# A change to a kernel

A Trainium2 kernel in raw Bass. Each change is traced through the code before it is run; then its result is given, and at the end why.

## The inputs

From the reference program:

~~~python
D_MODEL = 1024
BATCH = 1
SEQ = 512
DEPTH = 4
N_MIXERS = 4
EPS = 1e-6
D_FF = 2816
FFN_CONV = 3
D_RNN = 1280
LRU_BLOCKS = 10
LRU_BLK = D_RNN // LRU_BLOCKS
LRU_CONV = 4
LRU_C = 8.0
D_INNER = 2 * D_MODEL
SSD_HEAD_DIM = 64
SSD_HEADS = D_INNER // SSD_HEAD_DIM
SSD_GROUPS = 4
SSD_HPG = SSD_HEADS // SSD_GROUPS
SSD_STATE = 128
SSD_CONV = 4
SSD_CHUNK = 128
SSD_GN = SSD_GROUPS * SSD_STATE
SSD_CONV_DIM = D_INNER + 2 * SSD_GN
SSD_IN = D_INNER + SSD_CONV_DIM + SSD_HEADS
SWA_HEAD_DIM = 64
SWA_Q_HEADS = D_MODEL // SWA_HEAD_DIM
SWA_KV_HEADS = 4
SWA_GQA = SWA_Q_HEADS // SWA_KV_HEADS
SWA_IN = (SWA_Q_HEADS + 2 * SWA_KV_HEADS) * SWA_HEAD_DIM
WINDOW = 128
SWA_BLOCK = 128
ROPE_THETA = 500000.0
ROT_DIM = SWA_HEAD_DIM // 4
HGRN_EXPAND = 128
HGRN_HEADS = D_MODEL // HGRN_EXPAND
HGRN_DK = HGRN_EXPAND
HGRN_DV = D_MODEL // HGRN_HEADS
HGRN_FD = HGRN_HEADS * HGRN_DK
HGRN_IN = 2 * HGRN_FD + 2 * D_MODEL
HGRN_CHUNK = 64
N_LRU = (DEPTH + 3) // 4
~~~

The reference program's inputs, by name, type and shape:

~~~text
x: float32 [1, 512, 1024]
mix_norm: float32 [4, 1024]
ffn_norm: float32 [4, 1024]
ffn_w_up: float32 [4, 1024, 5632]
ffn_conv_w: float32 [4, 3, 5632]
ffn_conv_b: float32 [4, 5632]
ffn_w_down: float32 [4, 2816, 1024]
lru_w_in: float32 [1, 1024, 2560]
lru_conv_w: float32 [1, 4, 1280]
lru_conv_b: float32 [1, 1280]
lru_w_gate: float32 [1, 10, 128, 256]
lru_b_gate: float32 [1, 10, 256]
lru_lambda: float32 [1, 1280]
lru_w_out: float32 [1, 1280, 1024]
ssd_w_in: float32 [1, 1024, 5152]
ssd_conv_w: float32 [1, 4, 3072]
ssd_conv_b: float32 [1, 3072]
ssd_dt_bias: float32 [1, 32]
ssd_a_log: float32 [1, 32]
ssd_d: float32 [1, 32]
ssd_norm: float32 [1, 2048]
ssd_w_out: float32 [1, 2048, 1024]
swa_w_in: float32 [1, 1024, 1536]
swa_q_norm: float32 [1, 64]
swa_k_norm: float32 [1, 64]
swa_sinks: float32 [1, 16]
swa_w_out: float32 [1, 1024, 1024]
hgrn_w_in: float32 [1, 1024, 4096]
hgrn_norm: float32 [1, 128]
hgrn_w_out: float32 [1, 1024, 1024]
hgrn_lower_bounds: float32 [4, 1024]
~~~

## The kernel

This version passes the check below. Parts that the changes do not touch are left out, as marked.

~~~python
from contextlib import ExitStack
import numpy as np
import concourse.bass as bass
from concourse import mybir
ALU = mybir.AluOpType
ACT = mybir.ActivationFunctionType
AX = mybir.AxisListType
F32 = mybir.dt.float32
BF16 = mybir.dt.bfloat16
F32R = mybir.dt.float32r
I32 = mybir.dt.int32
P = 128
S = 512
D = 1024
DT = D // P
DEPTH = 4
EPS = 1e-6
FF_T = 2816 // P
LRU_T = 1280 // P
LRU_C = 8.0
SSD_T = 2048 // P
SSD_G = 4
SSD_TG = SSD_T // SSD_G
# ... lines 24 to 26 left out
HG_H = 8
RING = 4
PANEL = DT * P
PIECE = 2 * P
# ... lines 31 to 40 stand in the diff
def out_words(job):
    words = {out_panel(job, o, i): (k1 - k0) * P for o in range(DT) for i, (k0, k1) in enumerate(OUT_PARTS[job])}
    return [words[i] for i in range(len(words))]
MIXER_IN = (("lru", 2 * LRU_T), ("ssd", 1 + 10 * SSD_G), ("swa", 12), ("hgrn", 4 * HG_H))
# ... lines 45 to 50 left out
PARAMS = {}
def _columns():
    at = 0
# ... lines 54 to 66 left out
def _constants():
    at = 0
# ... lines 69 to 75 left out
class Core:
    def __init__(self, nc, ctx, dram):
# ... lines 78 to 83 left out
        self.w1 = sb("w_big", [P, RING, PANEL], F32R)
        self.w2 = sb("w_rest", [P, RING, PANEL], BF16)
        self.x1 = sb("x_big", [P, DT, S], F32R)
        self.x2 = sb("x_rest", [P, DT, S], BF16)
        self.rstd = sb("rstd", [P, S])
        self.factor = sb("inner_factor", [P, S])
        self.sq = sb("x_sq", [P, 2, S])
        self.sqsum = sb("x_sqsum", [P, S])
        self.par = sb("params", [P, NPARAM])
        self.shifted_gain = sb("shifted_gain", [P, 2 * DEPTH * DT])
        self.con = sb("consts", [P, NCONST])
        base = self._at
        self.y1 = sb("y_big", [P, SSD_T, S], F32R)
        self.y2 = sb("y_rest", [P, SSD_T, S], BF16)
        self.arena_at = self._at
# ... lines 99 to 106 stand in the diff
        self.ffn_raw = sb("ffn_raw", [P, 2, 2, S + 2])
        self.ffn_silu = sb("ffn_silu_out", [P, 2, S])
        self.ps = ctx.enter_context(nc.psum_tensor("psum", [P, 8, S], F32))
        self._sems = {}
        self.rounded, self.pads = 0, 0
        self.panel0, self.tile0, self.bank0, self.count, p, t, bank = {}, {}, {}, {}, 0, 0, 0
        for name, sizes in ORDER:
            tiles = DT if name in OUT_PARTS else len(sizes)
            if name == "swa_out":
                bank = 2
            self.panel0[name], self.tile0[name], self.bank0[name] = p, t, bank
            self.count[name] = len(sizes)
            p, t, bank = p + len(sizes), t + tiles, (bank + tiles) % 4
    def sb(self, name, shape, dt=F32):
        size = int(np.prod(shape[1:])) * (2 if dt == BF16 else 4)
# ... lines 122 to 129 stand in the diff
        return self._sems[name]
    def p(self, name, i=0):
        a, n = PARAMS[name]
        assert i < n if isinstance(i, int) else True
        return self.par[:, bass.ds(i + a, 1)]
# ... lines 135 to 139 left out
    def bank(self, job, i):
        return (self.bank0[job] + i) % 4
    def free(self, job, i):
        return self.tile0[job] + i + 1
    def evicted(self, job, i):
        return 4 + self.tile0[job] + i + 1
    def split(self, job, i):
        return self.panel0[job] + i + 1
    def used(self, job, i):
        return self.panel0[job] + i + 1
def weights_sync(sp, k, n):
# ... lines 151 to 156 stand in the diff
        n = k.rounded
        slot, lo, words = n % RING, PANEL // 2 if n == 0 else 0, PANELS[n][2]
        if n >= RING:
            act.wait_ge(k.s("panel_used"), n - RING + 1)
        act.wait_ge(k.s(f"panel_landed{slot}"), 16 * (n // RING + 1))
        act.activation(k.w1[:, slot, lo:words], k.w[:, slot, lo:words], ACT.Copy, scale=(SHIFT - 1) / SHIFT
                       ).then_inc(k.s("panel_big"), 1)
        k.rounded += 1
def round_ahead(act, k, job, i):
    round_until(act, k, k.panel0[job] + i + RING)
def weights_gpsimd(pool, k, n):
    slot, lo, words = n % RING, PANEL // 2 if n == 0 else 0, PANELS[n][2]
    pool.wait_ge(k.s("panel_big"), n + 2)
    for at in range(lo, words, PIECE):
# ... lines 171 to 188 stand in the diff
                   ).then_inc(k.s("panel_big"), 1)
def first_rest(dve, k):
    half = PANEL // 2
# ... lines 192 to 200 stand in the diff
    for q in range(k0, k1):
        if fresh is not None:
            pe.wait_ge(k.s("x_hi"), DT * fresh + q + 1)
        pe.matmul(out, k.w1[:, slot, q * m:(q + 1) * m], k.x1[:, q, :], start=q == 0, stop=False)
def in_rest(pe, k, job, i, k0=0, k1=DT, m=P, fresh=None, bank=None):
    slot = k.slot(job, i)
    out = k.ps[0:m, k.bank(job, i) if bank is None else bank, :]
    for q in range(k0, k1):
        if fresh is not None:
            pe.wait_ge(k.s("x_split"), DT * fresh + q + 1)
        mm = pe.matmul(out, k.w2[:, slot, q * m:(q + 1) * m], k.x2[:, q, :], start=False, stop=q == DT - 1)
    if k1 == DT:
        mm.then_inc(k.s("panel_used"), 1)
def in_tile(pe, k, job, i, k0=0, k1=DT, m=P, fresh=None, bank=None):
    in_big(pe, k, job, i, k0, k1, m, fresh, bank)
    pe.wait_ge(k.s("panel_split"), k.split(job, i))
    in_rest(pe, k, job, i, k0, k1, m, fresh, bank)
def in_begin(pe, k, job, i):
    pe.wait_ge(k.s("panel_big"), k.split(job, i) + 1)
    pe.wait_ge(k.s("banks_free"), k.free(job, i))
def out_steps(pe, k, job, o, k0, k1, y1, y2):
    out, kt = k.ps[:, k.bank(job, o), :], OUT_PARTS[job][-1][1]
    for part, (p0, p1) in enumerate(OUT_PARTS[job]):
# ... lines 224 to 241 left out
def gain(k, c, o, n=1):
    a = PARAMS["ffn_norm" if c % 2 else "mix_norm"][0] + DT * (c // 2) + o
    return k.par[:, a:a + n]
# ... lines 245 to 249 left out
def residual_scalar(act, k, c, job):
    for o in range(DT):
        at = DT * c + o
        if job is not None:
            last = out_panel(job, o, len(OUT_PARTS[job]) - 1)
            round_ahead(act, k, job, last - 1)
            act.wait_ge(k.s("banks_free"), k.evicted(job, o))
# ... lines 257 to 262 stand in the diff
            act.wait_ge(k.s("x_split"), DT * c + o - 1)
        act.activation(k.ps[:, 5 + o % 2, :], k.x[:, o, :], ACT.Identity, scale=gain(k, c, o)
                       ).then_inc(k.s("x_scaled"), 1)
        if o >= 3:
            act.wait_ge(k.s("sq_summed"), (DT - 1) * c + o - 2)
        act.activation(k.sq[:, o % 2, :] if o else k.ps[:, 7, :], k.x[:, o, :], ACT.Square
                       ).then_inc(k.s("x_squared"), 1)
# ... lines 270 to 284 stand in the diff
        return
    dve.wait_ge(k.s("x_squared"), DT * c + o + 1)
    if o > 1:
        dve.wait_ge(k.s("sq_summed"), (DT - 1) * c + o - 1)
    dve.tensor_tensor(k.ps[:, 7, :] if o < DT - 1 else k.sqsum[:, :], k.sq[:, o % 2, :], k.ps[:, 7, :], ALU.add
                      ).then_inc(k.s("sq_summed"), 1)
def split_x(dve, k, c, o):
    dve.wait_ge(k.s("x_hi"), DT * c + o + 1)
# ... lines 293 to 309 stand in the diff
        add_to_residual(dve, k, job, o)
        if c is not None:
            split_x(dve, k, c, o)
            sum_squares(dve, k, c, o)
def add_to_residual(dve, k, job, o):
    dve.wait_ge(k.s("panel_used"), k.used(job, out_panel(job, o, len(OUT_PARTS[job]) - 1)))
    x = k.x[:, o, :]
    dve.scalar_tensor_tensor(x, k.ps[:, k.bank(job, o), :], SHIFT, x, ALU.mult, ALU.add
                             ).then_inc(k.s("banks_free"), 1)
def inverse_root(act, k, out, mean, name, n, shift=1.0):
    act.activation(out, mean, ACT.Ln, bias=k.p("eps" if shift == 1.0 else "eps_shifted"), scale=shift ** -2
                   ).then_inc(k.s(name + "_log"), 1)
    act.wait_ge(k.s(name + "_log"), n)
    act.activation(out, out, ACT.Exp, scale=-0.5).then_inc(k.s(name), 1)
# ... lines 324 to 334 left out
def norm_tensor(pe, k, c):
    if c == 0:
        pe.wait_ge(k.s("consts_landed"), 16)
    pe.wait_ge(k.s("sq_summed"), (DT - 1) * (c + 1))
    pe.matmul(k.ps[:, 4, :], k.c("mean"), k.sqsum[:, :], start=True, stop=True
              ).then_inc(k.s("norm_summed"), 1)
class Chain:
    def __init__(self, eng, k, name):
        self.eng, self.k, self.name, self.n = eng, k, name, 0
    def __call__(self, ins):
        self.n += 1
        ins.then_inc(self.k.s(self.name), 1)
        self.eng.wait_ge(self.k.s(self.name), self.n)
class Arena:
    def __init__(self, k, at=0):
        self.k, self.at = k, at
    def take(self, *shape, dt=F32):
        n = int(np.prod(shape))
        words = n if dt != BF16 else (n + 1) // 2
        v = self.k.arena[:, self.at:self.at + words]
        self.at += words
        assert self.at <= self.k.arena.shape[1], self.at
        if dt != F32:
            v = v.bitcast(dt)
        if len(shape) == 1:
            return v
        names = "abcd"[:len(shape)]
        return v.rearrange("p (%s) -> p %s" % (" ".join(names), " ".join(names)),
                           **{n: s for n, s in zip(names, shape)})
# ... lines 364 to 368 left out
    job = f"up{l}"
    for i in range(2 * FF_T):
        in_begin(pe, k, job, i)
        in_tile(pe, k, job, i, fresh=None if i else 2 * l + 1)
        if i == 0:
            norm_tensor(pe, k, 2 * l + 1)
    job, early = f"dn{l}", OUT_EARLY[f"dn{l}"]
# ... lines 376 to 381 left out
def ffn_scalar(act, k, l):
    n, job = FF_T * l, f"up{l}"
    def biased(j, half, out, signal):
        act.wait_ge(k.s("banks_free"), k.evicted(job, up_panel(j, half)))
        act.activation(out, k.ffn_raw[:, j % 2, half, 2:], ACT.Identity,
                       bias=k.p("ffn_conv_b", j + (l * 2 * FF_T + half * FF_T)),
                       scale=k.p("ffn_conv_w", j + ((l * 3 + 2) * 2 * FF_T + half * FF_T))
                       ).then_inc(k.s(signal), 1)
    def high(j):
        act.wait_ge(k.s("ffn_gated"), n + j + 1)
        act.activation(k.g1[:, j, :], k.ps[:, lin_bank(j), :], ACT.Copy, scale=1 / SHIFT
                       ).then_inc(k.s("ffn_hi"), 1)
# ... lines 394 to 410 left out
def ffn_vector(dve, k, l):
# ... lines 412 to 415 left out
        job, i = f"up{l}", up_panel(j, half)
# ... lines 417 to 421 left out
        for tap in (1, 0):
# ... lines 423 to 427 left out
    def gate(j):
        out = k.ps[:, lin_bank(j), :]
        taps(j, 0, out, "ffn_lin_biased", "ffn_lin_tapped")
        dve.wait_ge(k.s("ffn_lin_tapped"), 2 * (n + j + 1))
        dve.wait_ge(k.s("ffn_silu"), n + j + 1)
        dve.tensor_tensor(out, out, k.ffn_silu[:, j % 2, :], ALU.mult).then_inc(k.s("ffn_gated"), 1)
    def rest(j):
        dve.wait_ge(k.s("ffn_hi"), n + j + 1)
        dve.scalar_tensor_tensor(k.g2[:, j, :], k.g1[:, j, :].bitcast(F32), 1 - SHIFT, k.ps[:, lin_bank(j), :],
                                 ALU.mult, ALU.add).then_inc(k.s("g_split"), 1)
    for j in range(FF_T):
# ... lines 439 to 443 left out
        if j:
            rest(j - 1)
    gate(FF_T - 1)
    rest(FF_T - 1)
# ... lines 448 to 457 stand in the diff
    chained(dve.tensor_tensor(z, e, z, ALU.mult))
    chained(dve.tensor_tensor(e, z, z, ALU.mult))
    chained(dve.tensor_scalar(size, e, 1.0 / 17, None, ALU.mult))
    for odd in (15, 13, 11, 9, 7, 5, 3):
        chained(dve.scalar_tensor_tensor(size, size, 1.0 / odd, e, ALU.add, ALU.mult))
    chained(dve.scalar_tensor_tensor(size, size, 1.0, z, ALU.add, ALU.mult))
    chained(dve.scalar_tensor_tensor(out, size, 2.0, out, ALU.mult, ALU.add))
# ... lines 465 to 653 stand in the diff
    def __init__(self, k):
        a = Arena(k)
        self.x = k.y.rearrange("p (g t) s -> p g t s", t=SSD_TG)
# ... lines 657 to 660 left out
        self.raw = a.take(2, S + 3)
# ... lines 662 to 675 left out
        self.dtx, self.size, self.e, self.q = (k.y[:, SSD_TG + n, :] for n in range(4))
# ... lines 677 to 682 left out
SSD_EARLY_ORDER = [(o, q) for o in range(SSD_EARLY) for q in range(SSD_T // 2)]
SSD_EARLY_ORDER += [(o, q) for o in range(SSD_EARLY) for q in range(SSD_T // 2, SSD_EARLY_K)]
def ssd_events():
    ev = [("dt", 0, 0)]
    last = None
    for g in range(SSD_G):
        for i in range(10):
# ... lines 690 to 701 left out
            last = (g, i)
# ... lines 703 to 722 left out
def ssd_tensor(pe, k):
    b = SsdBuffers(k)
    job = "ssd_in"
# ... lines 726 to 728 left out
        in_tile(pe, k, job, 0, m=SSD_ROWS, fresh=2)
# ... lines 730 to 740 left out
            out_steps(pe, k, "ssd_out", o, q, q + 1, k.y1, k.y2)
# ... lines 742 to 758 left out
        pe.wait_ge(k.s("banks_free"), k.evicted(job, ssd_tile(g, 5)))
# ... lines 760 to 786 left out
    def seg(g, r):
# ... lines 788 to 794 left out
        bank = 5 + r % 2
# ... lines 796 to 850 left out
def ssd_scalar(act, k):
# ... lines 852 to 866 left out
    def conv(g, i):
        act.wait_ge(k.s("ssd_raw"), 10 * g + i + 1)
        if i < 6:
            ch = ssd_channel(g, i)
            act.activation(ssd_conv(k, g, i), b.raw[:, i % 2, 3:], ACT.Identity, bias=k.p("ssd_conv_b", ch),
                           scale=k.p("ssd_conv_w", 3 * 24 + ch)).then_inc(k.s("ssd_biased"), 1)
# ... lines 873 to 894 left out
    def out(g, r):
        if r % 2:
# ... lines 897 to 900 left out
            act.activation(k.sq[:, t % 2, :], b.x[:, g, r // 2, :], ACT.Square,
                           scale=mean_scale(SSD_TG * P)).then_inc(k.s("ssd_sq"), 1)
# ... lines 903 to 910 left out
    def early(g, n):
        used = [at for at, (o, q) in enumerate(SSD_EARLY_ORDER) if q in (7, 15) and at < 3 * n]
# ... lines 913 to 919 left out
def ssd_vector(dve, k):
    b = SsdBuffers(k)
    job = "ssd_in"
    R = slice(0, SSD_ROWS)
    pad(dve, k, b.raw[:, :, 0:3])
    norm_vector(dve, k, 2)
    def dt(g, i):
# ... lines 927 to 930 left out
        dve.wait_ge(k.s("panel_used"), k.used(job, 0))
        dve.tensor_tensor(b.dtx[R], k.ps[R, k.bank(job, 0), :], k.rstd[R], ALU.mult
                          ).then_inc(k.s("banks_free"), 1)
        dve.wait_ge(k.s("banks_free"), k.evicted(job, 0))
# ... lines 935 to 941 stand in the diff
        chain(dve.tensor_tensor_scan(b.dtx[R], b.start[R], b.size[R], 0.0, ALU.mult, ALU.add))
        hi, mid = b.e[R].bitcast(BF16)[:, 0:S], b.e[R].bitcast(BF16)[:, S:2 * S]
        chain(dve.tensor_copy(hi, b.dtx[R]))
# ... lines 945 to 949 left out
        dve.tensor_scalar(b.ncs3[R], b.cs3[R], -1.0, None, ALU.mult).then_inc(k.s("ssd_cs"), 1)
# ... lines 951 to 960 left out
    def conv(g, i):
        dve.wait_ge(k.s("panel_used"), k.used(job, ssd_tile(g, i)))
        conv, ci = ssd_conv(k, g, i), 6 * g + i
# ... lines 964 to 971 left out
        for n, tap in enumerate((2, 1, 0)):
# ... lines 973 to 989 left out
    def states(g, part):
        def decay(c):
            dve.wait_ge(k.s("ssd_prev"), 5 * g + 2 * c - 1)
            dve.tensor_tensor(by_head(b.prev[:, c, :]), by_head(b.prev[:, c - 1, :]), heads_of(b.dec, c, g),
                              ALU.mult).then_inc(k.s("ssd_prev"), 1)
# ... lines 995 to 1039 left out
        dve.wait_ge(k.s("banks_free"), k.evicted(job, ssd_tile(g, 9)))
# ... lines 1041 to 1050 left out
    def finish(g, _):
# ... lines 1052 to 1061 left out
        def rest(t):
            n = SSD_TG * g + t
            dve.wait_ge(k.s("ssd_y_hi"), n + 1)
            dve.scalar_tensor_tensor(k.y2[:, n, :], k.y1[:, n, :].bitcast(F32), 1 - SHIFT, k.ps[:, finish_bank(t), :],
                                     ALU.mult, ALU.add).then_inc(k.s("ssd_y_split"), 1)
# ... lines 1067 to 1076 left out
HG_HALVES = 8
# ... lines 1078 to 1094 left out
HG_EARLY = [(HG_H * HG_HALVES + n, n // 3, n % 3 * 2, n % 3 * 2 + 2) for n in range(9)]
HG_EARLY += [(HG_H * HG_HALVES + 10, 3, a, a + 2) for a in (0, 2, 4)]
HG_EARLY += [(HG_H * HG_HALVES + 10, o, 6, HG_EARLY_K) for o in range(4)]
def hgrn_events():
    ev = []
    for slot in range((HG_H - 1) * HG_HALVES + HG_TAIL_AT + HG_TAIL):
        h, half = divmod(slot, HG_HALVES)
# ... lines 1102 to 1115 left out
    job = "hgrn_in"
    chunk = [slice(c * P, (c + 1) * P) for c in range(NC)]
    def half(h, i):
        n, part = 4 * h + i // 2, i % 2
# ... lines 1120 to 1125 left out
        _, o, k0, k1 = HG_EARLY[i]
        pe.wait_ge(k.s("hgrn_y_split"), k1)
        out_steps(pe, k, "hgrn_out", o, k0, k1, k.y1, k.y2)
# ... lines 1129 to 1186 left out
    job = "hgrn_in"
# ... lines 1188 to 1225 left out
    job = "hgrn_in"
# ... lines 1227 to 1247 left out
        bank = k.bank(job, n)
# ... lines 1249 to 1256 left out
        dve.tensor_tensor(place, k.ps[:, bank, :], k.rstd[:, :], ALU.mult).then_inc(k.s("banks_free"), 1)
# ... lines 1258 to 1333 left out
        t, at = self.table, 0
# ... lines 1335 to 1337 left out
        self.raw = a.take(2, S)
# ... lines 1339 to 1344 left out
        self.mx, self.neg, self.sum, self.esink, self.inv = (a.take(2, 2, 2) for _ in range(5))
SWA_SCORE_AT = 12
SWA_EARLY = [(24, 0, 0, 2), (25, 0, 2, 4), (25, 1, 0, 2), (26, 1, 2, 4), (27, 0, 4, 5), (27, 1, 4, 5),
# ... lines 1348 to 1374 left out
def swa_tensor(pe, k):
    b = SwaBuffers(k)
    job = "swa_in"
# ... lines 1378 to 1380 left out
            pe.wait_ge(k.s("banks_free"), 4 + k.tile0[job] + max(i - 1, 0))
        half = DT // 2
# ... lines 1383 to 1386 left out
        _, o, k0, k1 = SWA_EARLY[i]
# ... lines 1388 to 1390 left out
        out_steps(pe, k, "swa_out", o, k0, k1, k.y1, k.y2)
# ... lines 1392 to 1441 left out
    def pv(t, m):
# ... lines 1443 to 1445 left out
        for a in range(2):
            pe.wait_ge(k.s(f"swa_pt{a}"), un + 1)
            head = 2 * (t // 4) + a
            for blk in range(2):
                n = 2 * m + blk
                for kh in range(2):
                    chunk = max(n - 1, 0) + kh
                    at = (2 * blk + kh) * P
# ... lines 1454 to 1462 left out
def swa_scalar(act, k):
    b = SwaBuffers(k)
    job = "swa_in"
# ... lines 1466 to 1493 left out
    def scale(t, m):
# ... lines 1495 to 1513 left out
def swa_vector(dve, k):
    b = SwaBuffers(k)
    job = "swa_in"
# ... lines 1517 to 1546 left out
    def score(t, m):
# ... lines 1548 to 1558 left out
        at = sink0 + 8 * (t // 4) + t % 4
# ... lines 1560 to 1565 left out
    def scale(t, m):
# ... lines 1567 to 1590 left out
def program(nc, dram, layers):
    with ExitStack() as ctx:
# ... lines 1593 to 1595 left out
        def _(sp):
            n, half = PARAMS["ffn_norm"][0], PANEL // 2
# ... lines 1598 to 1607 left out
            for j in (2, 3):
                sp.dma_start(k.w[:, j, 0:PANEL], dram["lru_in"][j]).then_inc(k.s(f"panel_landed{j}"), 16)
            sp.dma_start(LruBuffers(k).gate_w, dram["lru_gates"]).then_inc(k.s("lru_gate_landed"), 16)
            for n in range(RING, len(PANELS)):
                weights_sync(sp, k, n)
            for o in range(DT):
                sp.wait_ge(k.s("banks_free"), k.evicted(f"dn{layers[-1]}", o))
                sp.dma_start(dram["out"][:, o, :], k.x[:, o, :]).then_inc(k.s("out_stored"), 16)
            sp.wait_ge(k.s("out_stored"), 16 * DT)
        @block.gpsimd
# ... lines 1618 to 1625 stand in the diff
                MIX_TENSOR[l](pe, k)
                out_tensor(pe, k, f"{MIXER[l]}_out", f"{MIXER[l]}_y_split", OUT_BEGUN[l])
                ffn_tensor(pe, k, l)
        @block.scalar
        def _(act):
# ... lines 1631 to 1634 left out
            for l in layers:
                MIX_SCALAR[l](act, k)
                act.wait_ge(k.s("gains_shifted"), 2 * DEPTH)
# ... lines 1638 to 1642 left out
                    norm_scalar(act, k, 2 * l + 2)
        @block.vector
        def _(dve):
            dve.memset(k.rstd[:, :], 0.0).then_inc(k.s("banks_free"), 4)
# ... lines 1647 to 1655 stand in the diff
                ffn_vector(dve, k, l)
                residual_vector(dve, k, 2 * l + 2 if l != layers[-1] else None, f"dn{l}")
MIXER = ("lru", "ssd", "swa", "hgrn")
def panels(w, kt, groups):
    w = w.reshape(kt, P, -1)
    return np.stack([np.ascontiguousarray(w[:, :, g].transpose(1, 0, 2)).reshape(P, -1) for g in groups])
# ... lines 1662 to 1664 left out
    for part, (k0, k1) in enumerate(OUT_PARTS[job]):
# ... lines 1666 to 1669 left out
def span(*starts, width=P):
    return np.concatenate([np.arange(a, a + width) for a in starts])
def columns(v):
    return np.ascontiguousarray(np.asarray(v).reshape(-1, P).T)
def ssd_panels(w):
    x, B, C, dt = SSD_T * P, 2 * SSD_T * P, (2 * SSD_T + SSD_G) * P, (2 * SSD_T + 2 * SSD_G) * P
    first = panels(w, DT, [span(dt, dt, dt, width=SSD_DT)])
    first = np.pad(first, ((0, 0), (0, 0), (0, DT * P - first.shape[2])))
    groups = []
    for g in range(SSD_G):
        at = SSD_TG * P * g
# ... lines 1681 to 1686 left out
def swa_table():
# ... lines 1688 to 1704 left out
    half = (i[:, None] // 64 == i // 64) / 64
# ... lines 1706 to 1709 left out
    return np.stack(m, axis=1).astype(np.int32)
def layout(inputs):
    a = {n: np.asarray(v) for n, v in inputs.items()}
    out = {"x": a["x"][0].T.reshape(DT, P, S).transpose(1, 0, 2)}
# ... lines 1714 to 1720 stand in the diff
        "eps": np.full((P, 1), EPS, np.float32),
        "eps_shifted": np.full((P, 1), EPS / SHIFT ** 2, np.float32),
        "mix_norm": columns(a["mix_norm"]), "ffn_norm": columns(a["ffn_norm"]),
# ... lines 1724 to 1772 left out
~~~

## The check

Each version is built for the chip and then run in the instruction-level simulator with its race detector on. The run must end, and the outputs must be finite and agree with the reference within bounds. A version can fail by a data race, a semaphore race, a deadlock, NaN or inf, wrong values, a read of memory that it has not written, or a refusal by the build. The simulator fills memory that was never written with NaN and refuses most reads of bytes that still belong to an earlier tile.

## Change 1, to the kernel above

~~~diff
--- before.py
+++ after.py
@@ -31,10 +31,10 @@
 SHIFT = 512.0
 def parts(bounds):
     return list(zip(bounds, bounds[1:]))
-OUT_PARTS = {"lru_out": parts((0, 5, 10)), "ssd_out": parts((0, 8, 16)), "swa_out": parts((0, 8)),
+OUT_PARTS = {"lru_out": parts((0, 8, 10)), "ssd_out": parts((0, 8, 16)), "swa_out": parts((0, 8)),
              "hgrn_out": parts((0, 8))}
 OUT_PARTS.update({f"dn{l}": parts((0, 8, 15, 22)) for l in range(DEPTH)})
-OUT_EARLY = {"lru_out": 2, "ssd_out": 4, "swa_out": 2, "hgrn_out": 4, **{f"dn{l}": 2 for l in range(DEPTH)}}
+OUT_EARLY = {"lru_out": 4, "ssd_out": 4, "swa_out": 2, "hgrn_out": 4, **{f"dn{l}": 2 for l in range(DEPTH)}}
 def out_panel(job, o, part):
     early, n = OUT_EARLY[job], len(OUT_PARTS[job])
     return part * early + o if o < early else n * o + part
@@ -99,8 +99,6 @@
         self.arena = sb("arena", [P, (SBUF_END - self._at) // 4])
         self._at = base
         self.y = sb("y_plain", [P, SSD_T, S])
-        self.lru_gate_big = self.over_arena("lru_gate_big", LRU_PAIRS_AT, [P, LRU_T * 256], F32R)
-        self.lru_conv_big = self.over_arena("lru_conv_big", LRU_PAIRS_AT + LRU_T * 256, [P, 2, S], F32R)
         self._at = base
         self.g1 = sb("g_big", [P, FF_T, S], F32R)
         self.g2 = sb("g_rest", [P, FF_T, S], BF16)
@@ -122,8 +120,6 @@
         at = self._at
         self._at = (at + size + 31) // 32 * 32
         return self.nc.alloc_sbuf_tensor_at(name, shape, dt, offset=at)
-    def over_arena(self, name, word, shape, dt):
-        return self.nc.alloc_sbuf_tensor_at(name, shape, dt, offset=self.arena_at + 4 * word)
     def s(self, name):
         if name not in self._sems:
             self._sems[name] = self._ctx.enter_context(self.nc.semaphore(name))
@@ -151,6 +147,8 @@
     job, i, words = PANELS[n]
     if n >= RING:
         sp.wait_ge(k.s("panel_split"), n - RING + 1)
+    if n == RING:
+        sp.wait_ge(k.s("first_rest"), 1)
     sp.dma_start(k.w[:, n % RING, 0:words], k.dram[job][i][:, 0:words]).then_inc(k.s(f"panel_landed{n % RING}"), 16)
 def round_until(act, k, last):
     while k.rounded <= min(last, len(PANELS) - 1):
@@ -171,18 +169,6 @@
         a = slice(at, min(at + PIECE, words))
         rest = pool.tensor_tensor(k.w2[:, slot, a], k.w[:, slot, a], k.w1[:, slot, a].bitcast(F32), ALU.subtract)
     rest.then_inc(k.s("panel_split"), 1)
-def gate_weights_scalar(act, k, part):
-    b = LruBuffers(k)
-    a = b.gate_parts[part]
-    act.wait_ge(k.s("lru_gate_landed"), 16)
-    act.activation(b.gate_big[:, a], b.gate_w[:, a], ACT.Copy, scale=(SHIFT - 1) / SHIFT
-                   ).then_inc(k.s("lru_gate_big"), 1)
-def gate_weights_gpsimd(pool, k, part):
-    b = LruBuffers(k)
-    a = b.gate_parts[part]
-    pool.wait_ge(k.s("lru_gate_big"), part + 1)
-    pool.tensor_tensor(b.gate_rest[:, a], b.gate_w[:, a], b.gate_big[:, a].bitcast(F32), ALU.subtract
-                       ).then_inc(k.s("lru_gate_w"), 1)
 def first_round(act, k):
     act.wait_ge(k.s("first_landed"), 16)
     act.activation(k.w1[:, 0, 0:PANEL // 2], k.w[:, 0, 0:PANEL // 2], ACT.Copy, scale=(SHIFT - 1) / SHIFT
@@ -192,9 +178,6 @@
     dve.wait_ge(k.s("panel_big"), 1)
     dve.tensor_tensor(k.w2[:, 0, 0:half], k.w[:, 0, 0:half], k.w1[:, 0, 0:half].bitcast(F32), ALU.subtract
                       ).then_inc(k.s("first_rest"), 1)
-def paired(pe, out, w_big, w_rest, a_big, a_rest, start, stop):
-    pe.matmul(out, w_big, a_big, start=start, stop=False)
-    return pe.matmul(out, w_rest, a_rest, start=False, stop=stop)
 def in_big(pe, k, job, i, k0=0, k1=DT, m=P, fresh=None, bank=None):
     slot = k.slot(job, i)
     out = k.ps[0:m, k.bank(job, i) if bank is None else bank, :]
@@ -257,6 +240,8 @@
             round_ahead(act, k, job, last)
         else:
             act.wait_ge(k.s(f"x{o}_landed"), 16)
+            if o == 2:
+                round_until(act, k, 0)
         act.activation(k.x1[:, o, :], k.x[:, o, :], ACT.Identity, scale=k.shifted_gain[:, at:at + 1]
                        ).then_inc(k.s("x_hi"), 1)
         if o >= 2:
@@ -270,15 +255,8 @@
 def first_scalar(act, k):
     act.wait_ge(k.s("gains_landed"), 16)
     first_round(act, k)
-    for o in range(DT):
-        act.wait_ge(k.s("x_scaled"), o + 1)
-        act.activation(k.x1[:, o, :], k.ps[:, 5 + o % 2, :], ACT.Copy, scale=1 / SHIFT).then_inc(k.s("x_hi"), 1)
-        if o >= 3:
-            act.wait_ge(k.s("sq_summed"), o - 2)
-        act.activation(k.sq[:, o % 2, :] if o else k.ps[:, 7, :], k.x[:, o, :], ACT.Square
-                       ).then_inc(k.s("x_squared"), 1)
-        if o == 1:
-            round_until(act, k, 0)
+    act.wait_ge(k.s("gains_shifted"), 1)
+    residual_scalar(act, k, 0, None)
     round_until(act, k, 2)
 def sum_squares(dve, k, c, o):
     if o == 0:
@@ -293,17 +271,16 @@
     dve.wait_ge(k.s("x_scaled"), DT * c + o + 1)
     dve.scalar_tensor_tensor(k.x2[:, o, :], k.x1[:, o, :].bitcast(F32), 1 - SHIFT, k.ps[:, 5 + o % 2, :],
                              ALU.mult, ALU.add).then_inc(k.s("x_split"), 1)
+def shift_gain(dve, k, c):
+    dve.tensor_scalar(k.shifted_gain[:, DT * c:DT * (c + 1)], gain(k, c, 0, DT), 1 / SHIFT, None, ALU.mult
+                      ).then_inc(k.s("gains_shifted"), 1)
 def first_vector(dve, k):
     dve.wait_ge(k.s("gains_landed"), 16)
+    shift_gain(dve, k, 0)
     for o in range(DT):
-        dve.wait_ge(k.s(f"x{o}_landed"), 16)
-        if o >= 2:
-            dve.wait_ge(k.s("x_split"), o - 1)
-        dve.tensor_scalar(k.ps[:, 5 + o % 2, :], k.x[:, o, :], gain(k, 0, o), None, ALU.mult
-                          ).then_inc(k.s("x_scaled"), 1)
+        split_x(dve, k, 0, o)
         if o == 0:
             first_rest(dve, k)
-        split_x(dve, k, 0, o)
         sum_squares(dve, k, 0, o)
 def residual_vector(dve, k, c, job):
     for o in range(DT):
@@ -448,10 +425,10 @@
 def softplus_scalar(act, k, name, n_abs, e):
     act.wait_ge(k.s(name), 2)
     act.activation(e, n_abs, ACT.Exp, scale=-1.0).then_inc(k.s(name + "_exp"), 1)
-def softplus_vector(dve, k, name, x, size, e, z, out):
-    chained = Chain(dve, k, name)
+def softplus_begin(dve, chained, x, size, out):
     chained(dve.tensor_scalar(out, x, 0.0, None, ALU.max))
     chained(dve.scalar_tensor_tensor(size, x, -1.0, x, ALU.mult, ALU.max))
+def softplus_end(dve, k, name, chained, size, e, z, out):
     dve.wait_ge(k.s(name + "_exp"), 1)
     chained(dve.tensor_scalar(z, e, 2.0, None, ALU.add))
     chained(dve.reciprocal(z, z))
@@ -465,189 +442,258 @@
 class LruBuffers:
     def __init__(self, k):
         a = Arena(k)
-        self.gate = a.take(2, S)
-        self.inner = a.take(2, S)
+        self.gate = a.take(4, S)
         self.raw = a.take(2, S + 3)
-        self.tanh_r, self.tanh_i, self.a, self.th, self.s, self.wu, self.h = (a.take(S) for _ in range(7))
+        self.conv, self.a, self.th, self.root = (a.take(2, S) for _ in range(4))
         self.half_rate = a.take(LRU_T)
         self.neg_half_rate = a.take(LRU_T)
         self.half_bias = a.take(2 * LRU_T)
         self.nlam, self.t0, self.t1, self.t2, self.t3 = (a.take(LRU_T) for _ in range(5))
         self.gate_w = a.take(LRU_T * 256)
-        self.gate_rest = a.take(LRU_T * 256, dt=BF16)
-        self.conv_rest = a.take(2, S, dt=BF16)
-        self.gate_big, self.conv_big = k.lru_gate_big, k.lru_conv_big
-        assert a.at <= LRU_PAIRS_AT
-        self.gate_parts = (slice(0, 512), slice(512, LRU_T * 256))
-LRU_PAIRS_AT = 11136
 GELU_A = float(np.sqrt(2.0 / np.pi))
 GELU_B = GELU_A * 0.044715
-LRU_BEGUN = 7
-def conv_bank(u):
-    return 7 if u else 4
+LRU_BEGUN = 8
+def raw_tile(j):
+    return 4 * (j // 2) + j % 2
+def gate_tile(j):
+    return raw_tile(j) + 2
+def r_bank(k, j):
+    return k.ps[:, 4 if j % 2 else 5, :]
+def i_bank(k, j):
+    return k.ps[:, 7 if j % 2 else 6, :]
 def lru_tensor(pe, k):
     b = LruBuffers(k)
-    job, T = "lru_in", LRU_T
-    def project(j):
-        for i in (2 * j, 2 * j + 1):
-            if i:
-                in_begin(pe, k, job, i)
-                in_tile(pe, k, job, i)
-                continue
-            pe.wait_ge(k.s("panel_big"), 1)
-            pe.wait_ge(k.s("banks_free"), k.free(job, 0))
-            in_big(pe, k, job, 0, 0, DT // 2, fresh=0)
-            pe.wait_ge(k.s("panel_big"), k.split(job, 0) + 1)
-            in_big(pe, k, job, 0, DT // 2, DT, fresh=0)
-            pe.wait_ge(k.s("first_rest"), 1)
-            in_rest(pe, k, job, 0, 0, DT // 2, fresh=0)
-            pe.wait_ge(k.s("panel_split"), k.split(job, 0))
-            in_rest(pe, k, job, 0, DT // 2, DT, fresh=0)
-            norm_tensor(pe, k, 0)
+    job = "lru_in"
+    def first():
+        pe.wait_ge(k.s("panel_big"), 1)
+        pe.wait_ge(k.s("banks_free"), k.free(job, 0))
+        in_big(pe, k, job, 0, 0, DT // 2, fresh=0)
+        pe.wait_ge(k.s("panel_big"), k.split(job, 0) + 1)
+        in_big(pe, k, job, 0, DT // 2, DT, fresh=0)
+        pe.wait_ge(k.s("first_rest"), 1)
+        in_rest(pe, k, job, 0, 0, DT // 2, fresh=0)
+        pe.wait_ge(k.s("panel_split"), k.split(job, 0))
+        in_rest(pe, k, job, 0, DT // 2, DT, fresh=0)
+        norm_tensor(pe, k, 0)
+    def project(i):
+        in_begin(pe, k, job, i)
+        in_tile(pe, k, job, i)
     def gates(j):
-        pe.wait_ge(k.s("lru_conv_split"), j + 1)
+        pe.wait_ge(k.s("banks_free"), k.evicted(job, raw_tile(j)))
+        if j == 0:
+            pe.wait_ge(k.s("lru_gate_landed"), 16)
+        if j >= 2:
+            pe.wait_ge(k.s("lru_y_split"), j - 1)
+        at = j * 2 * P
+        pe.matmul(r_bank(k, j), b.gate_w[:, at:at + P], b.conv[:, j % 2, :], start=True, stop=True
+                  ).then_inc(k.s("lru_r_done"), 1)
+        pe.matmul(i_bank(k, j), b.gate_w[:, at + P:at + 2 * P], b.conv[:, j % 2, :], start=True, stop=True
+                  ).then_inc(k.s("lru_i_done"), 1)
+    for j in range(0, LRU_T, 2):
         if j:
-            pe.wait_ge(k.s("lru_gates_read"), j * 2)
-            pe.wait_ge(k.s("lru_s"), j)
-        if j in (0, 2):
-            pe.wait_ge(k.s("lru_gate_w"), 1 + j // 2)
-        for half in range(2):
-            a = slice(j * 256 + half * P, j * 256 + (half + 1) * P)
-            paired(pe, k.ps[:, 5 + half, :], b.gate_big[:, a], b.gate_rest[:, a],
-                   b.conv_big[:, j % 2, :], b.conv_rest[:, j % 2, :], True, True
-                   ).then_inc(k.s("lru_i_done" if half else "lru_r_done"), 1)
-    project(0)
-    project(1)
-    gates(0)
-    for j in range(2, T):
-        project(j)
-        gates(j - 1)
+            project(raw_tile(j))
+        else:
+            first()
+        project(raw_tile(j + 1))
+        project(gate_tile(j))
+        gates(j)
+        project(gate_tile(j + 1))
+        gates(j + 1)
     pe.wait_ge(k.s("lru_y_split"), LRU_BEGUN)
-    out_steps(pe, k, "lru_out", 0, 0, LRU_BEGUN, k.y1, k.y2)
-    gates(T - 1)
-    out_steps(pe, k, "lru_out", 1, 0, LRU_BEGUN, k.y1, k.y2)
+    for o in range(OUT_EARLY["lru_out"]):
+        out_steps(pe, k, "lru_out", o, 0, LRU_BEGUN, k.y1, k.y2)
 def lru_scalar(act, k):
     b = LruBuffers(k)
     job = "lru_in"
+    def bias(j):
+        act.wait_ge(k.s("lru_raw"), j + 1)
+        act.activation(k.ps[:, k.bank(job, raw_tile(j)), :], b.raw[:, j % 2, 3:], ACT.Identity,
+                       bias=k.p("lru_conv_b", j), scale=k.p("lru_conv_w", j + 3 * LRU_T)
+                       ).then_inc(k.s("lru_biased"), 1)
+        round_ahead(act, k, job, raw_tile(j))
+    def square(j):
+        act.wait_ge(k.s("lru_gate"), j + 1)
+        act.activation(k.ps[:, k.bank(job, gate_tile(j)), :], b.gate[:, j % 4, :], ACT.Square,
+                       scale=float(np.sqrt(GELU_B))).then_inc(k.s("lru_gate_sq"), 1)
+    def gelu(j):
+        act.wait_ge(k.s("lru_inner"), j + 1)
+        inner = k.ps[:, k.bank(job, gate_tile(j)), :]
+        act.activation(inner, inner, ACT.Tanh).then_inc(k.s("lru_gate_tanh"), 1)
+    def gates(j):
+        r, i, u = r_bank(k, j), i_bank(k, j), j % 2
+        act.wait_ge(k.s("lru_r_done"), j + 1)
+        act.activation(r, r, ACT.Tanh, bias=b.half_bias[:, bass.ds(j, 1)], scale=0.5).then_inc(k.s("lru_gates_read"), 1)
+        act.wait_ge(k.s("lru_i_done"), j + 1)
+        act.activation(i, i, ACT.Tanh, bias=b.half_bias[:, bass.ds(j + LRU_T, 1)], scale=0.5
+                       ).then_inc(k.s("lru_gates_read"), 1)
+    def decay(j):
+        r, u = r_bank(k, j), j % 2
+        rate, neg = b.half_rate[:, bass.ds(j, 1)], b.neg_half_rate[:, bass.ds(j, 1)]
+        act.wait_ge(k.s("lru_gates_read"), 2 * j + 1)
+        if j >= 2:
+            act.wait_ge(k.s("lru_y"), 3 * (j - 2) + 2)
+        act.activation(b.a[:, u, :], r, ACT.Exp, bias=rate, scale=rate).then_inc(k.s("lru_decay"), 1)
+        if j >= 2:
+            act.wait_ge(k.s("lru_s"), j - 1)
+        act.activation(b.th[:, u, :], r, ACT.Tanh, bias=neg, scale=neg).then_inc(k.s("lru_decay"), 1)
+    def square_decay(j):
+        act.wait_ge(k.s("lru_decay"), 3 * j + 2)
+        act.activation(r_bank(k, j), b.a[:, j % 2, :], ACT.Square).then_inc(k.s("lru_decay"), 1)
+    def root(j):
+        act.wait_ge(k.s("lru_s"), j + 2)
+        act.activation(b.root[:, :, :], b.root[:, :, :], ACT.Sqrt, scale=0.25).then_inc(k.s("lru_root"), 1)
+    def high(j):
+        act.wait_ge(k.s("lru_y"), 3 * j + 3)
+        act.activation(k.y1[:, j, :], r_bank(k, j), ACT.Copy, scale=1 / SHIFT).then_inc(k.s("lru_y_hi"), 1)
     softplus_scalar(act, k, "lru_softplus", b.t0, b.t1)
-    def decay(j):
-        act.wait_ge(k.s("lru_r_done"), j + 1)
-        act.activation(b.tanh_r, k.ps[:, 5, :], ACT.Tanh, bias=b.half_bias[:, bass.ds(j, 1)], scale=0.5 * SHIFT
-                       ).then_inc(k.s("lru_gates_read"), 1)
-        act.wait_ge(k.s("lru_i_done"), j + 1)
-        act.activation(b.tanh_i, k.ps[:, 6, :], ACT.Tanh, bias=b.half_bias[:, bass.ds(j + LRU_T, 1)],
-                       scale=0.5 * SHIFT).then_inc(k.s("lru_gates_read"), 1)
-        act.wait_ge(k.s("lru_gates_read"), j * 2 + 1)
-        rate, neg = b.half_rate[:, bass.ds(j, 1)], b.neg_half_rate[:, bass.ds(j, 1)]
-        act.activation(b.a, b.tanh_r, ACT.Exp, bias=rate, scale=rate).then_inc(k.s("lru_decay"), 1)
-        act.activation(b.th, b.tanh_r, ACT.Tanh, bias=neg, scale=neg).then_inc(k.s("lru_decay"), 1)
-        act.wait_ge(k.s("lru_decay"), j * 3 + 1)
-        act.activation(k.ps[:, 5, :], b.a, ACT.Square).then_inc(k.s("lru_decay"), 1)
-    def unit(j, u, conv, rec):
-        if conv:
-            act.wait_ge(k.s("banks_free"), k.evicted(job, 2 * j))
-            act.activation(b.inner[:, u, :], b.gate[:, u, :], ACT.Square).then_inc(k.s("lru_gate_sq"), 1)
-            act.wait_ge(k.s("banks_free"), k.evicted(job, 2 * j + 1))
-            if j >= 2:
-                act.wait_ge(k.s("lru_y_split"), j - 1)
-            act.activation(k.ps[:, conv_bank(u), :], b.raw[:, u, 3:], ACT.Identity, bias=k.p("lru_conv_b", j),
-                           scale=k.p("lru_conv_w", j + 3 * LRU_T)).then_inc(k.s("lru_biased"), 1)
-            if j == 0:
-                gate_weights_scalar(act, k, 0)
-            round_ahead(act, k, job, 2 * j + 1)
-            if j == 0:
-                gate_weights_scalar(act, k, 1)
-        else:
-            round_ahead(act, k, "lru_out", 0)
-        if rec:
-            decay(j - 1)
-        if conv:
-            act.wait_ge(k.s("lru_inner"), j * 2 + 2)
-            act.activation(b.inner[:, u, :], b.inner[:, u, :], ACT.Tanh).then_inc(k.s("lru_gate_tanh"), 1)
-            act.wait_ge(k.s("lru_tapped"), j * 3 + 3)
-            act.activation(b.conv_big[:, u, :], k.ps[:, conv_bank(u), :], ACT.Copy, scale=1 / SHIFT
-                           ).then_inc(k.s("lru_conv_hi"), 1)
-        if rec:
-            r = j - 1
-            act.wait_ge(k.s("lru_s"), r + 1)
-            act.activation(b.s, b.s, ACT.Sqrt).then_inc(k.s("lru_root"), 1)
-            act.wait_ge(k.s("lru_y"), r * 3 + 3)
-            act.activation(k.y1[:, r, :], k.ps[:, conv_bank(1 - u), :], ACT.Copy, scale=1 / SHIFT
-                           ).then_inc(k.s("lru_y_hi"), 1)
+    round_until(act, k, 3)
     act.wait_ge(k.s("lru_constants"), 3)
-    unit(0, 0, True, False)
-    for j in range(1, LRU_T):
-        unit(j, j % 2, True, True)
-    unit(LRU_T, LRU_T % 2, False, True)
+    for j in range(0, LRU_T, 2):
+        if j:
+            root(j - 2)
+        bias(j)
+        if j:
+            high(j - 2)
+        bias(j + 1)
+        if j:
+            high(j - 1)
+        square(j)
+        round_ahead(act, k, job, gate_tile(j))
+        gates(j)
+        gelu(j)
+        decay(j)
+        square(j + 1)
+        square_decay(j)
+        round_ahead(act, k, job, gate_tile(j + 1))
+        gelu(j + 1)
+        gates(j + 1)
+        decay(j + 1)
+        square_decay(j + 1)
+    last = LRU_T - 2
+    root(last)
+    high(last)
+    high(last + 1)
 def lru_vector(dve, k):
     b = LruBuffers(k)
     job = "lru_in"
+    def raw(j):
+        dve.wait_ge(k.s("panel_used"), k.used(job, raw_tile(j)))
+        if j >= 2:
+            dve.wait_ge(k.s("banks_free"), k.evicted(job, raw_tile(j - 2)))
+        dve.tensor_tensor(b.raw[:, j % 2, 3:], k.ps[:, k.bank(job, raw_tile(j)), :], k.rstd[:, :], ALU.mult
+                          ).then_inc(k.s("lru_raw"), 1)
+    def tap(j, n):
+        conv, at = k.ps[:, k.bank(job, raw_tile(j)), :], 2 - n
+        if n == 0:
+            dve.wait_ge(k.s("lru_biased"), j + 1)
+        else:
+            dve.wait_ge(k.s("lru_tapped"), 2 * j + n)
+        if n == 2 and j >= 2:
+            dve.wait_ge(k.s("lru_gated"), j - 1)
+        dve.scalar_tensor_tensor(b.conv[:, j % 2, :] if n == 2 else conv, b.raw[:, j % 2, at:at + S],
+                                 k.p("lru_conv_w", j + at * LRU_T), conv, ALU.mult, ALU.add
+                                 ).then_inc(k.s("banks_free" if n == 2 else "lru_tapped"), 1)
+    def gate(j):
+        dve.wait_ge(k.s("panel_used"), k.used(job, gate_tile(j)))
+        if j >= 4:
+            dve.wait_ge(k.s("lru_y"), 3 * (j - 4) + 3)
+        dve.tensor_tensor(b.gate[:, j % 4, :], k.ps[:, k.bank(job, gate_tile(j)), :], k.rstd[:, :], ALU.mult
+                          ).then_inc(k.s("lru_gate"), 1)
+    def inner(j):
+        dve.wait_ge(k.s("lru_gate_sq"), j + 1)
+        bank = k.ps[:, k.bank(job, gate_tile(j)), :]
+        dve.scalar_tensor_tensor(bank, bank, GELU_A, b.gate[:, j % 4, :], ALU.add, ALU.mult
+                                 ).then_inc(k.s("lru_inner"), 1)
+    def gelu(j):
+        dve.wait_ge(k.s("lru_gate_tanh"), j + 1)
+        dve.scalar_tensor_tensor(b.gate[:, j % 4, :], k.ps[:, k.bank(job, gate_tile(j)), :], 1.0, b.gate[:, j % 4, :],
+                                 ALU.add, ALU.mult).then_inc(k.s("banks_free"), 1)
+    def kept(j):
+        dve.wait_ge(k.s("lru_decay"), 3 * j + 3)
+        if j >= 2:
+            dve.wait_ge(k.s("lru_y"), 3 * (j - 2) + 1)
+        dve.scalar_tensor_tensor(b.root[:, j % 2, :], r_bank(k, j), 1.0, b.th[:, j % 2, :], ALU.add, ALU.mult
+                                 ).then_inc(k.s("lru_s"), 1)
+    def gated(j):
+        dve.wait_ge(k.s("lru_gates_read"), 2 * j + 2)
+        i = i_bank(k, j)
+        dve.scalar_tensor_tensor(i, i, 1.0, b.conv[:, j % 2, :], ALU.add, ALU.mult).then_inc(k.s("lru_gated"), 1)
+    def rooted(j):
+        dve.wait_ge(k.s("lru_root"), j // 2 + 1)
+        dve.wait_ge(k.s("lru_gated"), j + 1)
+        i = i_bank(k, j)
+        dve.tensor_tensor(i, i, b.root[:, j % 2, :], ALU.mult).then_inc(k.s("lru_y"), 1)
+    def scan(j):
+        dve.wait_ge(k.s("lru_y"), 3 * j + 1)
+        dve.tensor_tensor_scan(r_bank(k, j), b.a[:, j % 2, :], i_bank(k, j), 0.0, ALU.mult, ALU.add
+                               ).then_inc(k.s("lru_y"), 1)
+    def joined(j):
+        dve.wait_ge(k.s("lru_y"), 3 * j + 2)
+        dve.wait_ge(k.s("banks_free"), k.evicted(job, gate_tile(j)))
+        y = r_bank(k, j)
+        dve.scalar_tensor_tensor(y, b.gate[:, j % 4, :], 0.5, y, ALU.mult, ALU.mult).then_inc(k.s("lru_y"), 1)
+    def rest(j):
+        dve.wait_ge(k.s("lru_y_hi"), j + 1)
+        dve.scalar_tensor_tensor(k.y2[:, j, :], k.y1[:, j, :].bitcast(F32), 1 - SHIFT, r_bank(k, j), ALU.mult, ALU.add
+                                 ).then_inc(k.s("lru_y_split"), 1)
     dve.tensor_scalar(b.nlam, k.par[:, PARAMS["lru_lambda"][0]:PARAMS["lru_lambda"][0] + LRU_T], -1.0, None,
                       ALU.mult).then_inc(k.s("lru_nlam"), 1)
     dve.wait_ge(k.s("lru_nlam"), 1)
-    softplus_vector(dve, k, "lru_softplus", b.nlam, b.t0, b.t1, b.t2, b.t3)
-    dve.tensor_scalar(b.half_rate, b.t3, -LRU_C / 2, None, ALU.mult).then_inc(k.s("lru_constants"), 1)
-    dve.tensor_scalar(b.neg_half_rate, b.t3, LRU_C / 2, None, ALU.mult).then_inc(k.s("lru_constants"), 1)
+    softplus = Chain(dve, k, "lru_softplus")
+    softplus_begin(dve, softplus, b.nlam, b.t0, b.t3)
     bias0 = PARAMS["lru_b_gate"][0]
     dve.tensor_scalar(b.half_bias, k.par[:, bias0:bias0 + 2 * LRU_T], 0.5, None, ALU.mult
                       ).then_inc(k.s("lru_constants"), 1)
     pad(dve, k, b.raw[:, :, 0:3])
     norm_vector(dve, k, 0)
-    def unit(j, u, here, rec):
-        r, v = j - 1, 1 - u
-        conv, past = k.ps[:, conv_bank(u), :], k.ps[:, conv_bank(v), :]
-        if here:
-            dve.wait_ge(k.s("panel_used"), k.used(job, 2 * j))
-            dve.tensor_tensor(b.gate[:, u, :], k.ps[:, k.bank(job, 2 * j), :], k.rstd[:, :], ALU.mult
-                              ).then_inc(k.s("banks_free"), 1)
-            dve.wait_ge(k.s("panel_used"), k.used(job, 2 * j + 1))
-            dve.tensor_tensor(b.raw[:, u, 3:], k.ps[:, k.bank(job, 2 * j + 1), :], k.rstd[:, :], ALU.mult
-                              ).then_inc(k.s("banks_free"), 1)
-            dve.wait_ge(k.s("lru_gate_sq"), j + 1)
-            dve.tensor_scalar(b.inner[:, u, :], b.inner[:, u, :], GELU_B, GELU_A, ALU.mult, ALU.add
-                              ).then_inc(k.s("lru_inner"), 1)
-            dve.wait_ge(k.s("lru_inner"), j * 2 + 1)
-            dve.tensor_tensor(b.inner[:, u, :], b.inner[:, u, :], b.gate[:, u, :], ALU.mult
-                              ).then_inc(k.s("lru_inner"), 1)
-            dve.wait_ge(k.s("lru_biased"), j + 1)
-            for n, tap in enumerate((2, 1, 0)):
-                if n:
-                    dve.wait_ge(k.s("lru_tapped"), j * 3 + n)
-                dve.scalar_tensor_tensor(conv, b.raw[:, u, tap:tap + S],
-                                         k.p("lru_conv_w", j + tap * LRU_T), conv, ALU.mult, ALU.add).then_inc(k.s("lru_tapped"), 1)
-        if rec:
-            dve.wait_ge(k.s("lru_decay"), r * 3 + 3)
-            dve.scalar_tensor_tensor(b.s, k.ps[:, 5, :], 1.0, b.th, ALU.add, ALU.mult).then_inc(k.s("lru_s"), 1)
-            dve.wait_ge(k.s("lru_gates_read"), r * 2 + 2)
-            dve.scalar_tensor_tensor(b.wu, b.tanh_i, 1.0, past, ALU.add, ALU.mult).then_inc(k.s("lru_gated"), 1)
-        if here:
-            dve.wait_ge(k.s("lru_tapped"), j * 3 + 3)
-            dve.wait_ge(k.s("lru_conv_hi"), j + 1)
-            dve.scalar_tensor_tensor(b.conv_rest[:, u, :], b.conv_big[:, u, :].bitcast(F32), 1 - SHIFT, conv,
-                                     ALU.mult, ALU.add).then_inc(k.s("lru_conv_split"), 1)
-        if rec:
-            dve.wait_ge(k.s("lru_gated"), r + 1)
-            dve.wait_ge(k.s("lru_root"), r + 1)
-            dve.scalar_tensor_tensor(b.wu, b.wu, 0.5, b.s, ALU.mult, ALU.mult).then_inc(k.s("lru_y"), 1)
-            dve.wait_ge(k.s("lru_y"), r * 3 + 1)
-            dve.tensor_tensor_scan(b.h, b.a, b.wu, 0.0, ALU.mult, ALU.add).then_inc(k.s("lru_y"), 1)
-        if here:
-            dve.wait_ge(k.s("lru_gate_tanh"), j + 1)
-            dve.scalar_tensor_tensor(b.gate[:, u, :], b.inner[:, u, :], 1.0, b.gate[:, u, :],
-                                     ALU.add, ALU.mult).then_inc(k.s("lru_gelu"), 1)
-        if rec:
-            dve.wait_ge(k.s("lru_y"), r * 3 + 2)
-            dve.wait_ge(k.s("lru_gelu"), r + 1)
-            dve.scalar_tensor_tensor(past, b.gate[:, v, :], 0.5, b.h, ALU.mult, ALU.mult
-                                     ).then_inc(k.s("lru_y"), 1)
-            dve.wait_ge(k.s("lru_y"), r * 3 + 3)
-            dve.wait_ge(k.s("lru_y_hi"), r + 1)
-            dve.scalar_tensor_tensor(k.y2[:, r, :], k.y1[:, r, :].bitcast(F32), 1 - SHIFT, past, ALU.mult, ALU.add
-                                     ).then_inc(k.s("lru_y_split"), 1)
-    unit(0, 0, True, False)
-    for j in range(1, LRU_T):
-        unit(j, j % 2, True, True)
-    unit(LRU_T, LRU_T % 2, False, True)
+    for j in range(0, LRU_T + 2, 2):
+        old, new = j >= 2, j < LRU_T
+        if old:
+            kept(j - 1)
+            gated(j - 1)
+        if new:
+            raw(j)
+        if j == 0:
+            softplus_end(dve, k, "lru_softplus", softplus, b.t0, b.t1, b.t2, b.t3)
+            dve.tensor_scalar(b.half_rate, b.t3, -LRU_C / 2, None, ALU.mult).then_inc(k.s("lru_constants"), 1)
+            dve.tensor_scalar(b.neg_half_rate, b.t3, LRU_C / 2, None, ALU.mult).then_inc(k.s("lru_constants"), 1)
+        if old:
+            rooted(j - 2)
+        if new:
+            tap(j, 0)
+        if old:
+            scan(j - 2)
+        if new:
+            tap(j, 1)
+        if old:
+            joined(j - 2)
+            rooted(j - 1)
+        if new:
+            tap(j, 2)
+        if old:
+            scan(j - 1)
+        if new:
+            raw(j + 1)
+        if old:
+            rest(j - 2)
+        if new:
+            tap(j + 1, 0)
+        if old:
+            joined(j - 1)
+        if new:
+            tap(j + 1, 1)
+            tap(j + 1, 2)
+        if old:
+            rest(j - 1)
+        if new:
+            gate(j)
+            inner(j)
+            gelu(j)
+            kept(j)
+            gated(j)
+            gate(j + 1)
+            inner(j + 1)
+            gelu(j + 1)
 SSD_DT = 32
 SSD_ROWS = 3 * SSD_DT
 class SsdBuffers:
@@ -935,7 +981,9 @@
         dve.tensor_scalar(b.dtx[R], b.dtx[R], k.p("ssd_dt_bias")[R], None, ALU.add
                           ).then_inc(k.s("ssd_dt_raw"), 1)
         dve.wait_ge(k.s("ssd_dt_raw"), 1)
-        softplus_vector(dve, k, "ssd_softplus", b.dtx[R], b.size[R], b.e[R], b.q[R], b.dt[R])
+        softplus = Chain(dve, k, "ssd_softplus")
+        softplus_begin(dve, softplus, b.dtx[R], b.size[R], b.dt[R])
+        softplus_end(dve, k, "ssd_softplus", softplus, b.size[R], b.e[R], b.q[R], b.dt[R])
         dve.wait_ge(k.s("ssd_ea"), 1)
         chain = Chain(dve, k, "ssd_chain")
         chain(dve.tensor_scalar(b.size[R], b.dt[R], b.ea, -1.0, ALU.mult, ALU.mult))
@@ -1618,8 +1666,6 @@
         def _(pool):
             for n in range(len(PANELS)):
                 weights_gpsimd(pool, k, n)
-                if n in (3, 5):
-                    gate_weights_gpsimd(pool, k, n // 5)
         @block.tensor
         def _(pe):
             for l in layers:
@@ -1647,9 +1693,8 @@
             first_vector(dve, k)
             dve.wait_ge(k.s("consts_landed"), 16)
             dve.wait_ge(k.s("params_landed"), 16)
-            for c in range(2 * DEPTH):
-                dve.tensor_scalar(k.shifted_gain[:, DT * c:DT * (c + 1)], gain(k, c, 0, DT), 1 / SHIFT, None, ALU.mult
-                                  ).then_inc(k.s("gains_shifted"), 1)
+            for c in range(1, 2 * DEPTH):
+                shift_gain(dve, k, c)
             for l in layers:
                 MIX_VECTOR[l](dve, k)
                 residual_vector(dve, k, 2 * l + 1, f"{MIXER[l]}_out")
@@ -1714,7 +1759,8 @@
     for l in range(DEPTH):
         out[f"up{l}"] = panels(a["ffn_w_up"][l], DT, [span(t * P) for j in range(FF_T) for t in (FF_T + j, j)])
         out[f"dn{l}"] = out_panels(f"dn{l}", a["ffn_w_down"][l])
-    out["lru_in"] = panels(a["lru_w_in"][0], DT, [span(t * P) for j in range(LRU_T) for t in (j, LRU_T + j)])
+    out["lru_in"] = panels(a["lru_w_in"][0], DT, [span(t * P) for j in range(0, LRU_T, 2)
+                                                    for t in (LRU_T + j, LRU_T + j + 1, j, j + 1)])
     out["lru_gates"] = a["lru_w_gate"][0].transpose(1, 0, 2).reshape(P, -1)
     out["lru_out"] = out_panels("lru_out", a["lru_w_out"][0])
     par = {
~~~

### Trace

1. Hunks in order.
 - `OUT_PARTS["lru_out"]` becomes (0,8,10), `OUT_EARLY` 4.
 - `over_arena` and its two F32R views go.
 - SP adds a wait on `first_rest` at panel `RING`.
 - The gate weight rounding on Act and Pool goes, and so does `paired`.
 - `residual_scalar` rounds panel 0 at o == 2 when `job` is None; `first_scalar` now calls it; `first_vector` calls `shift_gain` and `split_x`.
 - `softplus_vector` splits into begin and end.
 - `LruBuffers`, `lru_tensor`, `lru_scalar`, `lru_vector` are rewritten: banks 4 to 7 for the gates, `conv` in SBUF, semaphores `lru_raw`, `lru_gate`, `lru_inner`, `lru_decay`, `lru_y`.
 - `ssd_vector` calls the split softplus.
 - The Pool loop loses `gate_weights_gpsimd`; the gain loop starts at c = 1.
 - `lru_in` panels are reordered to raw, raw, gate, gate.

2. Output parts. Four early tiles run `out_steps(..., 0, LRU_BEGUN, ...)` with `LRU_BEGUN = 8`, which is the end of part (0, 8). `out_panel(job, o, 0)` = o for o < 4, so panels 0 to 3 are those four first parts. The counts agree.

3. Start-up. Can Act and DVE wait on each other? Act runs `first_round`, then waits `gains_shifted` 1, which DVE issues right after `gains_landed`. Act o = 0 and o = 1 give `x_hi` and `x_scaled`; DVE `split_x(0)` uses them, then `first_rest` waits `panel_big` 1, already given by `first_round`. At o = 2 Act rounds panel 0's second half behind a DMA wait only, then waits `x_split` 1, which DVE gives. Bank 5 (o even) is rewritten only after the split two trips earlier. This is closed by `act.wait_ge(k.s("x_split"), DT * c + o - 1)`.

4. SP's new wait: `first_rest` reaches 1 on DVE in trip o = 0. Panel 4 overwrites slot 0 of `k.w`, which `first_rest` reads, so this wait orders that read before the write. Nothing in `first_vector` needs panel 4. Closed.

5. Gate matmuls. `b.gate_w` and `b.conv` are plain F32 arena views, the same dtype as `k.c("mean")` and `k.sqsum` in `norm_tensor`, assuming the constant column is F32. `gates(0)` waits `lru_gate_landed` 16. The product is no longer divided by `SHIFT`, and the Tanh scale falls from `0.5 * SHIFT` to 0.5, which matches. The arena takes are 2048 + 1030 + 4096 + 90 + 2560 words, under the old pair offset of 11136.

6. Eviction order. Are `banks_free` increments in tile order? For j = 0 DVE gives `tap(0,2)`, `tap(1,2)`, `gelu(0)`, `gelu(1)`; tiles are raw 0 = 0, raw 1 = 1, gate 0 = 2, gate 1 = 3. The order matches `evicted`. Panel order in `layout`, (LRU_T+j, LRU_T+j+1, j, j+1), also matches.

7. The conv buffer: `tap(j, 2)` waits `lru_gated` j-1, and `gated(j-2)` itself waits for both Act reads of that unit's gate results, hence for both matmuls. For j + 1, `gated(j-1)` is issued at the top of the trip. No overwrite too early.

8. Split softplus. `softplus_begin` makes two chain steps; Act's exp waits `lru_softplus` 2. `softplus_end` runs on DVE after `raw(0)`, which waits `panel_used` 1. Panel 0 needs roundings already done in `first_scalar` (panels 0 to 2). `round_until(act, k, 3)` needs a DMA wait at most, and Act then waits `lru_constants` 3: one from `half_bias`, two after `softplus_end`. That can be reached.

9. First trip of the pair loop, j = 0. Act's printed order is:
 `bias(0)`, `bias(1)`, `square(0)`, `round_ahead`, `gates(0)`, `gelu(0)`, `decay(0)`, `square(1)`, `square_decay(0)`, ...
 DVE's printed order, after the taps, is:
 `gate(0)`, `inner(0)`, `gelu(0)`, `kept(0)`, `gated(0)`, `gate(1)`, `inner(1)`, `gelu(1)`.
 Does each wait have its increment ahead of it?
 - `bias(0)` and `bias(1)` wait `lru_raw` 1 and 2, from `raw(0)` and `raw(1)`. `raw(1)` follows `tap(0,2)`, which needs `lru_biased` 1 only. Fine. Their rounding reaches panels 4 and 5, with `panel_used` 1 and 2, available.
 - `square(0)` waits `lru_gate` 1: `gate(0)`. Panel 6 needs `panel_used` 3, which `gate(0)` had.
 - Act `gates(0)` waits `lru_r_done` 1 and `lru_i_done` 1; PE's `gates(0)` follows `project(gate_tile(0))` and needs `evicted` of tile 0, given by `tap(0,2)`. Fine.
 - `gelu(0)` on Act needs `lru_inner` 1, given.
 - `decay(0)` raises `lru_decay` to 2.

10. Still the first pair. On Act, `square(1)` begins with `act.wait_ge(k.s("lru_gate"), j + 1)`, that is `lru_gate` ≥ 2. The only increment of `lru_gate` is in `gate(j)`: one from `gate(0)`, the second from `gate(1)`. On DVE `gate(1)` stands after `kept(0)`, whose first line is `dve.wait_ge(k.s("lru_decay"), 3 * j + 3)`, that is `lru_decay` ≥ 3. After `decay(0)` the value is 2; the third comes from `square_decay(0)`, `act.activation(r_bank(k, j), b.a[:, j % 2, :], ACT.Square).then_inc(k.s("lru_decay"), 1)`, and it stands on Act after `square(1)`.

11. Is there another way to the third `lru_decay` or the second `lru_gate`? `decay(1)` comes later still on Act, and no printed line of another engine raises either semaphore. The PE's progress cannot help: tile 3 may be done, but `gate(1)` is behind `kept(0)` on DVE. The Trainium skill (the PSUM page) says the ScalarE and VectorE queues are strict FIFO, so neither instruction can overtake. Act waits for DVE's `gate(1)`, DVE waits for Act's `square_decay(0)`: a closed cycle, on every schedule.

12. Remaining places, briefly. The gate banks: `gates(j)` for j ≥ 2 waits `lru_y_split` j-1, after the last read by `rest(j-2)`. `root(j)` reads both halves after `lru_s` j+2. `ssd_vector` runs the same chain steps in the same order. No earlier build refusal or unordered access shows in the printed lines.

13. Weighing. The cycle between `square(1)` and `kept(0)` depends on no data and no timing, and is met in the first pair of the first layer. Everything before it closes on a printed wait. The forecast is that the run stops there without ending.

Verdict before the run: it deadlocks (chance of passing: 3 in 100).

### Result

The version deadlocked.

~~~text
DeadlockException: Deadlock detected!
simulate(): machine quiescent with 26 timeline(s) still parked — deadlock:
  core 0 I-106: parked on SemWait { wait: SyncWait { sync_type: semaphore, id: 117, ant_name: Some("panel_split"), wait_mode: sem_ge_imm, wait_value: Some(8), wait_reg: None }, receive_overhead_ns: 0 }
  core 0 I-13147: parked on SemWait { wait: SyncWait { sync_type: semaphore, id: 200, ant_name: Some("lru_gate"), wait_mode: sem_ge_imm, wait_value: Some(2), wait_reg: None }, receive_overhead_ns: 8 }
  core 0 I-16777: parked on SemWait { wait: SyncWait { sync_type: semaphore, id: 205, ant_name: Some("lru_decay"), wait_mode: sem_ge_imm, wait_value: Some(3), wait_reg: None }, receive_overhead_ns: 7 }
[cut]
~~~

## Trying a fix

Steps 10 and 11 found it: `lru_gate` ≥ 2 is Act's `square(1)`, `lru_decay` ≥ 3 is DVE's `kept(0)`. SP's `panel_split` ≥ 8 only follows, as panel 7 is unrounded. Putting `square_decay(j)` before `square(j + 1)` breaks the cycle in every pair.

~~~diff
--- before.py
+++ after.py
@@ -563,6 +563,6 @@
         gelu(j)
         decay(j)
+        square_decay(j)
         square(j + 1)
-        square_decay(j)
         round_ahead(act, k, job, gate_tile(j + 1))
         gelu(j + 1)
~~~

`square_decay(j)` waits only for Act's own `decay(j)`, so `kept(j)`, `gated(j)` and `gate(j + 1)` can follow, and then `square(j + 1)`. No count, bank or buffer changes. Later pairs and the tail, recounted through `root`, `high` and `rest`, close on printed waits. What remains is a fault hidden behind the deadlock, in the rewritten buffers, in the changed output parts or in left-out lines; that risk is modest. Chance of passing: 87 in 100.

The patched version passed the check.

The run confirms that the exchange ends the deadlock and that no second fault shows in the simulator; the patched version was not run on a chip. It cures the fault and adds no wait. It gives up only the early place of `square(j + 1)`, which now follows `square_decay(j)` on Act. On DVE, `gate(j + 1)` ahead of `kept(j)` would also open the cycle by the printed waits; no run tested that.

## Why change 1 failed

The rule comes from the code's issue order, with the Trainium skill's PSUM page: ScalarE and VectorE queues are strict FIFO, so an increment behind an unmet wait cannot arrive. Before the change, Act's `decay` issued the third `lru_decay` right after its own Exp and Tanh, with no wait on DVE between. DVE evicted both tiles of a unit before it waited for that increment. A chip would stall too, since its queues cannot reorder past the waits.

The trace in hindsight. The forecast of the first run was right by the real cause; steps 10 and 11 decided it. The wanted values stand in the message; the counts of 1 and 2 that the semaphores had reached come from the printed code.

Step 5 assumed the dtype of the `mean` constant, and step 8 passed over `norm_vector` and `norm_scalar`, whose lines are left out. The failing run reached `kept(0)`, which settles for the simulator that the start-up and softplus of steps 3, 4 and 8 do not block. The patched version ran to the end with values within bounds, so the doubts about the gate product, the output parts and the reuse of buffers in steps 2, 5, 7 and 12 are settled there as well. No second fault showed.

To carry over. When a change reorders stages on engines that issue in order, write each engine's issue list for the first trip, for a middle trip and for the tail. For each wait, check that its increment does not stand behind that same wait, either on the same engine or through a chain of waits on other engines.
